# A change to a kernel

A Trainium2 kernel in raw Bass. Each change is traced through the code before it is run; then its result is given, and at the end why.

## The inputs

From the reference program:

~~~python
D_MODEL = 1024
BATCH = 1
SEQ = 512
DEPTH = 1
CONV_WIDTH = 512
CONV_KERNEL = 31
N_HEADS = 8
HEAD_K = 64
HEAD_V = 64
KEY_DIM = N_HEADS * HEAD_K
VAL_DIM = N_HEADS * HEAD_V
SHORT_CONV = 4
CHUNK = 64
N_GROUPS = 4
EXPERTS_PER_GROUP = 8
N_EXPERTS = N_GROUPS * EXPERTS_PER_GROUP
TOP_K = 2
D_EXPERT = 256
EPS = 1e-6
IN_SPLITS = (2 * CONV_WIDTH, KEY_DIM, KEY_DIM, VAL_DIM, VAL_DIM, N_HEADS, N_HEADS, D_MODEL, D_MODEL)
D_IN = 2 * CONV_WIDTH + 2 * KEY_DIM + 2 * VAL_DIM + 2 * N_HEADS + 2 * D_MODEL
kernel_name = 'hybrid_conformer_gdn_hiermoe'
_drawn_inputs = setup_inputs
def setup_inputs(seed: int = 0) -> dict:
    key = jax.random.key(seed)
    ks = jax.random.split(key, 24)
    L = DEPTH
    def nrm(k, shape, scale):
        return jax.random.normal(k, shape, dtype=jnp.float32) * scale
    def gain(k, shape):
        return 1.0 + 0.01 * jax.random.normal(k, shape, dtype=jnp.float32)
    dt = jnp.exp(jax.random.uniform(ks[12], (L, N_HEADS), minval=np.log(1e-3), maxval=np.log(1e-1)))
    return {
        'x': nrm(ks[0], (BATCH, SEQ, D_MODEL), 1.0),
        'norm_mix_gain': gain(ks[1], (L, D_MODEL)),
        'w_in': nrm(ks[2], (L, D_MODEL, D_IN), D_MODEL ** -0.5),
        'conv_dw_w': nrm(ks[3], (L, CONV_KERNEL, CONV_WIDTH), CONV_KERNEL ** -0.5),
        'conv_dw_b': nrm(ks[4], (L, CONV_WIDTH), 0.01),
        'conv_ln_gain': gain(ks[5], (L, CONV_WIDTH)),
        'conv_ln_bias': nrm(ks[6], (L, CONV_WIDTH), 0.01),
        'w_conv_out': nrm(ks[7], (L, CONV_WIDTH, D_MODEL), CONV_WIDTH ** -0.5),
        'gdn_conv_w': nrm(ks[8], (L, SHORT_CONV, 2 * KEY_DIM + VAL_DIM), SHORT_CONV ** -0.5),
        'gdn_a_log': jnp.log(jax.random.uniform(ks[9], (L, N_HEADS), minval=1.0, maxval=16.0)),
        'gdn_dt_bias': jnp.log(jnp.expm1(dt)),
        'gdn_norm_gain': gain(ks[10], (L, HEAD_V)),
        'w_gdn_out': nrm(ks[11], (L, VAL_DIM, D_MODEL), VAL_DIM ** -0.5),
        'w_out': nrm(ks[13], (L, D_MODEL, D_MODEL), D_MODEL ** -0.5),
        'norm_ffn_gain': gain(ks[14], (L, D_MODEL)),
        'w_router_group': nrm(ks[15], (L, D_MODEL, N_GROUPS), D_MODEL ** -0.5),
        'b_router_group': nrm(ks[16], (L, N_GROUPS), 0.01),
        'w_router_expert': nrm(ks[17], (L, D_MODEL, N_EXPERTS), D_MODEL ** -0.5),
        'b_router_expert': nrm(ks[18], (L, N_EXPERTS), 0.01),
        'w_expert_gate': nrm(ks[19], (L, N_EXPERTS, D_MODEL, D_EXPERT), D_MODEL ** -0.5),
        'w_expert_up': nrm(ks[20], (L, N_EXPERTS, D_MODEL, D_EXPERT), D_MODEL ** -0.5),
        'w_expert_down': nrm(ks[21], (L, N_EXPERTS, D_EXPERT, D_MODEL), D_EXPERT ** -0.5),
        'final_norm_gain': gain(ks[22], (D_MODEL,)),
    }
def setup_inputs(seed=0):
    import zlib
    import numpy as np
    out = dict(_drawn_inputs(seed))
    spreads = {}
    factors = {'norm_mix_gain': 3.958,
     'conv_dw_b': 3.702,
     'conv_ln_gain': 5.928,
     'conv_ln_bias': 6.505,
     'gdn_norm_gain': 3.866,
     'norm_ffn_gain': 3.301,
     'b_router_group': 5.264,
     'b_router_expert': 3.43,
     'final_norm_gain': 5.655}
    for name, (base, spread) in spreads.items():
        noise = np.random.default_rng([zlib.crc32(name.encode()), seed]).standard_normal(out[name].shape)
        drawn = base * np.exp(spread * noise) if base else spread * noise
        out[name] = __import__('jax').numpy.asarray(drawn.astype(out[name].dtype))
    for name, factor in factors.items():
        out[name] = (out[name] * factor).astype(out[name].dtype)
    return out
~~~

## The kernel

This version passes the check below. Parts that the changes do not touch are left out, as marked.

~~~python
from contextlib import ExitStack
import concourse.bass as bass
from concourse import mybir
F32 = mybir.dt.float32
FR = mybir.dt.float32r
I32 = mybir.dt.int32
ACT = mybir.ActivationFunctionType
ALU = mybir.AluOpType
AX = mybir.AxisListType
P = 128
EPS = 1e-6
NEG = -1e30
# ... lines 13 to 19 left out
    def tell(self, ins, name, by=1):
        ins.then_inc(self[name], by)
        self.count[name] = self.count.get(name, 0) + by
        return self.count[name]
def hybrid_layer(nc, a, out, h2_rows, y_rows, h2T_keep, CAP):
    _, T, D = a["x"].shape
    KT = D // P
    NT = T // P
# ... lines 28 to 32 left out
    DK = VD // H
    NP = H // 2
    ST = a["gdn_conv_w"].shape[1]
    NG = a["w_router_group"].shape[2]
    NE = a["w_router_expert"].shape[2]
    EG = NE // NG
# ... lines 39 to 50 left out
    NR = NG + NE
    NZ = 2 * T // P
    NO_ROW = 4096.0
# ... lines 54 to 57 left out
    with ExitStack() as ctx:
        S = Signals(nc, ctx)
        tell = S.tell
        def wait(eng, name, n):
            if not isinstance(n, int) or n > 0:
                eng.wait_ge(S[name], n)
        top = [0]
        ARENA = 52800
        row_idx = ctx.enter_context(nc.sbuf_tensor("row_idx", [P, 2, NE], I32))
# ... lines 67 to 91 left out
        R_UP = take(CF * (T + TAPS - 1))
        R_ACC = take(CF * T)
        R_TMP = take(4 * T)
        def parts(name, off, *shape, dt=FR):
# ... lines 96 to 98 left out
            with ExitStack() as below:
                if off > 0:
                    below.enter_context(nc.sbuf_tensor(f"{name}_below", [P, off], F32))
# ... lines 102 to 125 left out
        R_O2 = R_RING + 2 * WSLOT + 2 * D + KT * NR + 64 - NR
        heT_hi = parts("heT_hi", R_O2, KT, CAP)
        heT_lo = parts("heT_lo", R_O2 + KT * CAP, KT, CAP)
        R_E0 = R_TMP + 10 * NT * NE + NT * NR + 3 * NT * NG + NR + 2
# ... lines 130 to 197 left out
        sm = {n: at(take(NT), NT) for n in ("ss1", "r1", "ss2", "r2", "ss3", "r3", "gm", "gs", "gp", "m1", "m2", "w1",
                                            "w2", "tt", "p1", "p2", "s1", "s2", "v1", "v2", "ix", "mx")}
# ... lines 200 to 204 left out
        wr = at(R_S2 + 2 * D, KT, NR)
        NL = 64
        wr_wide = [at(R_S2 + 2 * D + k * NR, NL) for k in range(KT)]
        o2 = R_S2 + 2 * D + KT * NR + NL - NR
# ... lines 209 to 214 left out
        NRT = NT * NE
        def rte(i):
            return at(rt + i * NRT, NT, NE)
        lg = at(rt + 10 * NRT, NT, NR)
        le, oh1, oh2, pos, Mx, cov, rtmp, desc, rtmp2 = (rte(i) for i in range(9))
# ... lines 220 to 225 left out
        ridx = at(R_UP + NT * D, 2, NE)
        assert NT * D + 2 * NE <= CF * (2 * T + TAPS - 1)
        ohg = at(rt + 10 * NRT + NT * NR, NT, NG)
        dg = at(rt + 10 * NRT + NT * NR + NT * NG, NT, NG)
        rbias = at(rt + 10 * NRT + NT * NR + 2 * NT * NG, NR)
        descg = at(rt + 10 * NRT + NT * NR + 2 * NT * NG + NR, NT, NG)
        ovf = at(rt + 10 * NRT + NT * NR + 3 * NT * NG + NR, 2)
        e0 = rt + 10 * NRT + NT * NR + 3 * NT * NG + NR + 2
# ... lines 234 to 241 left out
        bank = [ctx.enter_context(nc.psum_tensor(f"bank{i}", [P, 512], F32))[:, :] for i in range(8)]
        def bc(ap, shape):
            return ap.to_broadcast(shape)
        def heads(v):
            return v.rearrange("p (h d) -> p h d", h=H)
        def per_head(s, c):
            return bc(s[:, c, :].unsqueeze(2), [P, H, DK])
        jobs = {}
# ... lines 250 to 293 left out
        def _(pe):
            used = [None] * 8
            nxt = [0]
            held = []
            def begin(name, freed_by, b=None):
                if b is None:
                    while nxt[0] % 8 in held:
                        nxt[0] += 1
                    b = nxt[0] % 8
                    nxt[0] += 1
                if used[b] is not None:
                    wait(pe, *used[b])
                used[b] = freed_by
                jobs[name] = [b, None, None]
                return bank[b]
            def end(ins, name, fam):
                n = tell(ins, fam)
                jobs[name][1:] = [fam, n]
            wait(pe, "consts", 2)
            held.extend(dw_bank)
            for k in range(KT):
                b = begin(("hT", k), ("h_lo", k + 1))
# ... lines 316 to 320 left out
                end(ins, ("hT", k), "setup_mm")
            b = begin("par", ("setup_ready", 1))
# ... lines 323 to 329 left out
            end(ins, "par", "setup_mm")
# ... lines 331 to 335 left out
            b = begin("abT", ("h_hi", KT + 2))
# ... lines 337 to 341 left out
            end(ins, "abT", "setup_mm")
            def proj(chunk, f, name, freed_by, fam):
                b = begin(name, freed_by)
# ... lines 345 to 350 left out
                end(ins, name, fam)
                jobs[("w", s)] = (fam, S.count[fam])
            def tok_tr(src, p, name, freed_by, fam):
                b = begin(name, freed_by)
                for c in range(NT):
                    ins = pe.transpose(b[:, c * P:(c + 1) * P], src[:, p, c * P:(c + 1) * P], ident)
                end(ins, name, fam)
# ... lines 358 to 360 left out
            for f in range(NP):
                proj("k", f, ("qkv", f), ("tap_done", f + 1), "qkv_mm")
                if f == 0:
                    b = begin("ab", ("setup_ready", 2))
# ... lines 365 to 368 left out
                    end(ins, "ab", "setup_mm")
            b = begin("gcum", ("gcum_ready", 2))
# ... lines 371 to 374 left out
            end(ins, "gcum", "setup_mm")
# ... lines 376 to 386 left out
            def zg_piece(i):
                if i == 0:
                    zb.extend(begin(("zg", c), ("zg_silu", c + 1)) for c in range(NT))
                    held.extend(jobs[("zg", c)][0] for c in range(NT))
# ... lines 391 to 393 left out
                for c in range(NT):
                    cs = slice(c * P, (c + 1) * P)
                    for kk in range(KT // NPC):
                        k = i * KT // NPC + kk
                        ins = split_product(zb[c][:], (h_hi[:, k, cs], h_lo[:, k, cs]), (wh[:, kk, :], wl[:, kk, :]),
                                            k == 0, k == KT - 1)
                    if i == NPC - 1:
                        end(ins, ("zg", c), "zg_mm")
                if i < NPC - 1:
                    tell(ins, "zg_mm")
                else:
                    del held[len(dw_bank):]
                jobs[("w", s)] = ("zg_mm", S.count["zg_mm"])
# ... lines 407 to 411 left out
            def prep(h):
                t, r = h // 2, slice(DK * (h % 2), DK * (h % 2) + DK)
                b = begin(("G", h), ("dec_ready", h + 1))
# ... lines 415 to 417 left out
                end(ins, ("G", h), "G_mm")
                b = begin(("KK", h), ("M_ready", h + 1))
# ... lines 420 to 422 left out
                end(ins, ("KK", h), "gram_mm")
                b = begin(("QK", h), ("qk_ready", h + 1))
# ... lines 425 to 427 left out
                end(ins, ("QK", h), "gram_mm")
            def row_copies(grp, pairs):
                for pr in pairs:
                    b = begin(("row", grp, pr), ("rec_mul", grp * (SB - 1) + min(2 * pr + 2, SB - 1)))
# ... lines 432 to 436 left out
                    end(ins, ("row", grp, pr), "gram_mm")
            def first_T(hh):
                for h in hh:
                    b = begin(("T0", h), ("T_init", h + 1))
# ... lines 441 to 443 left out
                    end(ins, ("T0", h), "gram_mm")
            def pairs_X(hh):
                for h in hh:
                    q = h % GRP
                    b = begin(("X4", h), ("X4_ready", h + 1))
# ... lines 449 to 452 left out
                    end(ins, ("X4", h), "gram_mm")
            def pairs_D(hh):
                for h in hh:
                    q = h % GRP
                    b = begin(("D4", h), ("T_ready", h + 1))
# ... lines 458 to 460 left out
                    end(ins, ("D4", h), "gram_mm")
            def pairs_U(hh):
                for h in hh:
                    b = begin(("U4", h), ("U_tr_ready", h + 1))
# ... lines 465 to 467 left out
                    end(ins, ("U4", h), "gram_mm")
            def join_X(hh, s):
                for h in hh:
                    q = h % GRP
                    b = begin(("X", h, s), (f"X{s}_ready", h + 1))
# ... lines 473 to 475 left out
                    for c in range(NT):
                        for lo in range(0, P, 2 * s):
                            J, I = slice(lo, lo + s), slice(lo + s, lo + 2 * s)
                            ins = pe.matmul(b[I, c * P + lo:c * P + lo + s], MT[J, h, c, I], Tm[J, q, c, J], start=True,
                                            stop=True)
                    end(ins, ("X", h, s), "gram_mm")
            def join_D(hh, s):
                for h in hh:
                    q = h % GRP
                    b = begin(("D", h, s), (f"U{s}_ready", h + 1))
                    wait(pe, f"X{s}_ready", h + 1)
                    if s == HP:
                        wait(pe, "U32_ready", h + 1)
                    for c in range(NT):
                        for lo in range(0, P, 2 * s):
                            J, I = slice(lo, lo + s), slice(lo + s, lo + 2 * s)
                            ins = pe.matmul(b[J, c * P + lo + s:c * P + lo + 2 * s], Xm[I, q, c, J], U[I, h, c, I],
                                            start=True, stop=True)
                        if s < HP:
                            J, I = slice(0, s), slice(s, 2 * s)
                            ins = pe.matmul(b[I, c * P:c * P + s], U[I, h, c, I], Xm[I, q, c, J], start=True, stop=True)
                    end(ins, ("D", h, s), "D_mm")
# ... lines 498 to 501 left out
            held.clear()
# ... lines 503 to 524 left out
            def o_tr(c):
                b = begin(("oT", c), ("oT_ready", c + 1))
# ... lines 527 to 529 left out
                end(ins, ("oT", c), "oT_tr")
            for c in range(NT):
                cs = slice(c * P, (c + 1) * P)
                if c > 0:
                    b = begin(("KS", c), ("st_ready", 2 * c - 1))
                    wait(pe, "S_ready", 2 * c)
                    for p in range(NP):
                        ins = pe.matmul(b[:, p * P:(p + 1) * P], kT[:, p, cs], Sst[:, p, :], start=True, stop=True)
                    end(ins, ("KS", c), "scan_mm")
                b = begin(("VN", c), ("vn_ready", c + 1))
# ... lines 540 to 546 left out
                end(ins, ("VN", c), "scan_mm")
                gate()
                if c > 0:
                    b = begin(("QS", c), ("st_ready", 2 * c))
                    for p in range(NP):
                        ins = pe.matmul(b[:, p * P:(p + 1) * P], qT[:, p, cs], Sst[:, p, :], start=True, stop=True)
                    end(ins, ("QS", c), "QS_mm")
                wait(pe, "vn_ready", c + 1)
                if c < NT - 1:
                    b = begin(("DS", c), ("S_ready", 2 * c + 2))
# ... lines 557 to 560 left out
                    end(ins, ("DS", c), "scan_mm")
                b = begin(("OV", c), ("ov_read", c + 1))
# ... lines 563 to 566 left out
                end(ins, ("OV", c), "OV_mm")
# ... lines 568 to 570 left out
            b = begin("mean", ("xc_ready", CF))
# ... lines 572 to 574 left out
            end(ins, "mean", "scan_mm")
# ... lines 576 to 578 left out
            b = begin("var", ("sd_ready", 1))
# ... lines 580 to 583 left out
            jobs["var"][1:] = ["var_mm", CF]
# ... lines 585 to 589 left out
            for m in range(KT):
                b = begin(("yc", m), ("yc_ready", m + 1))
                wait(pe, "b_lo", m + 1)
                for f in range(CF):
                    ins = split_product(b[:], (b_hi[m % 2][:, f, :], b_lo[m % 2][:, f, :]),
                                        (u_hi[:, f, :], u_lo[:, f, :]), f == 0, f == CF - 1)
                end(ins, ("yc", m), "yc_mm")
            n = cidx["wgo"]
            wait(pe, *arrived[n])
            wait(pe, "br_lo", CF + 1)
            for m in range(KT):
                b = begin(("yd", m), ("yc_ready", KT + m + 1))
                wait(pe, "b_lo", KT + m + 1)
                for f in range(NP):
                    ins = split_product(b[:], (b_hi[m % 2][:, f, :], b_lo[m % 2][:, f, :]),
                                        (o_hi[:, f, :], o_lo[:, :, f, :]), f == 0, f == NP - 1)
                end(ins, ("yd", m), "yd_mm")
            def h2_tile(c):
                for half in range(2):
                    b = begin(("h2T", c, half), ("h2T_ready", 2 * c + half + 1))
                    wait(pe, "h2_ready", c + 1)
                    for k in range(4):
                        ins = pe.transpose(b[:, k * P:(k + 1) * P],
# ... lines 613 to 621 stand in the diff
                wait(pe, "h2T_ready", 2 * c + 2)
# ... lines 623 to 629 stand in the diff
                    if c == 0:
                        wait(pe, *arrived[n])
                    b = begin(("wo", c, hf), ("x1_ready", c * NH2 + hf + 1))
                    for m in range(KT):
                        if hf == 0 and c == 0:
                            wait(pe, "y_ready", m + 1)
# ... lines 636 to 665 stand in the diff
                wait(pe, *used[b])
            def ex_tr(e, g, j):
                wait(pe, f"ld_h{j}", 16 * g + 16)
                wait(pe, "heT_hi", 2 * e)
                wait(pe, "heT_lo", 2 * e)
                for k in range(KT):
                    o = bank[k // 4][:, (k % 4) * CAP:(k % 4 + 1) * CAP]
                    ins = pe.transpose(o, hs[j][0:CAP, :].rearrange("p (q k) -> p k q", k=KT)[:, k, :],
                                       ident[0:CAP, 0:CAP])
                    if k % 4 == 3:
                        ins.then_inc(S["ex_tr"], 1)
            def ex_gu(e, g, j):
                wait(pe, "heT_lo", 2 * e + 2)
                wait(pe, "ex_sil", e - 1)
                wait(pe, "ex_hid", e - 1)
                for k in range(KT):
                    if k % KH == 0:
                        wait(pe, "w_glo", 2 * e + 1 + k // KH)
                    ins = split_product(bank[2 + j % 2][0:CAP, :], (heT_hi[:, k, :], heT_lo[:, k, :]),
                                        (gu_hi[j % 2][:, :, k, :], gu_lo[j][:, :, k, :]), k == 0, k == KT - 1)
                ins.then_inc(S["ex_gu"], 1)
# ... lines 687 to 693 left out
            def ex_dn(e, g, j):
# ... lines 695 to 697 left out
                for hf in range(NH2):
                    for m in range(JE):
                        dh, dl = (w[:, m, hf * HALF:(hf + 1) * HALF] for w in (dn_hi, dn_lo[j]))
                        ins = split_product(bank[6 + hf][0:CAP, :], (hidT_hi[:, m, :], hidT_lo[:, m, :]), (dh, dl),
                                            m == 0, m == JE - 1)
                    ins.then_inc(S["ex_d0" if hf == 0 else "ex_d1"], 1)
# ... lines 704 to 723 left out
            with pe.If(fv > 0):
                with pe.Fori(0, NE) as e:
# ... lines 726 to 733 left out
                    for c in range(NT):
                        for hf in range(NH2):
                            if c == 0 and hf == 0:
                                pe.wait_ge(S["ov_hid"], e * JE + JE + 1)
                            pe.wait_ge(S["ov_acc"], e * 2 * NT + c * NH2 + hf + 1)
                            for m in range(JE):
                                ins = pe.matmul(bank[2][:], ohid[:, m, c * P:(c + 1) * P],
                                                wd[0][:, m, hf * HALF:(hf + 1) * HALF], start=(m == 0),
                                                stop=(m == JE - 1))
                            ins.then_inc(S["ov_d"], 1)
        def ready(eng, name):
            b, fam, n = jobs[name]
            wait(eng, fam, n)
            return bank[b]
        @block.sync
        def _(sp):
# ... lines 750 to 753 left out
            for dst, name in ((alog, "gdn_a_log"), (dtb, "gdn_dt_bias")):
                sp.dma_start(dst, a[name][0].partition_broadcast(P)).then_inc(S["ld_small"], 16)
# ... lines 756 to 782 left out
            wait(sp, *jobs[("QS", NT - 1)][1:])
# ... lines 784 to 803 left out
            sp.dma_start(wr[:, :, 0:NG], a["w_router_group"][0].rearrange("(p k) n -> p k n", k=KT)).then_inc(S["ld_part2"], 16)
            sp.dma_start(wr[:, :, NG:NR], a["w_router_expert"][0].rearrange("(p k) n -> p k n", k=KT)).then_inc(S["ld_part2"], 16)
# ... lines 806 to 847 left out
        def _(gp):
            n_chain = [0]
            def link(ins):
                n_chain[0] += 1
                ins.then_inc(S["pool_chain"], 1)
                gp.wait_ge(S["pool_chain"], n_chain[0])
            link(gp.memset(ones, 1.0))
            gp.memset(mean_w, 1.0 / CW).then_inc(S["consts"], 1)
            def sel(dst, src, pattern, base, cm, op=ALU.is_ge, fill=0.0):
                return gp.affine_select(out=dst, in_=src, compare_op=op, fill=fill, base=base, pattern=pattern,
                                        channel_multiplier=cm)
            sel(ident, ones, [[1, P]], 0, -1, ALU.is_equal).then_inc(S["consts"], 1)
# ... lines 860 to 874 left out
            def lo_part(s):
                gp.wait_ge(S["w_hi"], s + 1)
                gp.tensor_tensor(as_raw(w_lo[pslot(s)], s), raw(s), as_raw(w_hi[pslot(s)], s).bitcast(F32), ALU.subtract)\
# ... lines 878 to 891 left out
            def pair_mask(h):
# ... lines 893 to 896 left out
                gp.tensor_tensor(Xm[:, h % GRP, :, :], MT[:, h, :, :], bc(pair_m.unsqueeze(1), [P, NT, P]), ALU.mult)\
                    .then_inc(S["BT_ready"], 1)
            wait(gp, "zg_mm", NPC - 1 + NT)
            gp.tensor_copy(pick.rearrange("p k (b s) -> p k b s", s=SB),
                           bc(ident.rearrange("p (b k) -> p k b", k=SB)[:, 0:SB - 1, :].unsqueeze(3), [P, SB - 1, NB, SB]))\
# ... lines 902 to 912 left out
            for i in range(CF):
                gp.wait_ge(S["br_hi"], i + 1)
                gp.tensor_tensor(u_lo[:, i, :], acc[:, i, :], u_hi[:, i, :].bitcast(F32), ALU.subtract)\
# ... lines 916 to 919 left out
            gp.tensor_tensor(o_lo, vtok.rearrange("p c (f n) -> p c f n", f=NP),
                             o_hi.bitcast(F32).rearrange("p f (c n) -> p c f n", c=NT), ALU.subtract).then_inc(S["br_lo"], 1)
            for i in range(2 * KT):
                gp.wait_ge(S["b_hi"], i + 1)
                gp.tensor_tensor(b_lo[i % 2], branch_raw(i), b_hi[i % 2].bitcast(F32), ALU.subtract)\
# ... lines 925 to 929 left out
            gp.dma_start(rbias[:, 0:NG], a["b_router_group"][0].partition_broadcast(P)).then_inc(S["ld_rbias"], 16)
            gp.dma_start(rbias[:, NG:NR], a["b_router_expert"][0].partition_broadcast(P)).then_inc(S["ld_rbias"], 16)
            gp.memset(at(o2 - (NL - NR), NL - NR), 0.0).then_inc(S["rconst"], 1)
            gp.iota(desc, [[0, NT], [-1, NE]], NE, 0, allow_small_or_imprecise_dtypes=True).then_inc(S["rconst"], 1)
            gp.iota(descg, [[0, NT], [-1, NG]], NG, 0, allow_small_or_imprecise_dtypes=True).then_inc(S["rconst"], 1)
# ... lines 935 to 939 left out
            gp.wait_ge(S["idx_ready"], 1)
            gp.wait_ge(S["st_h2"], 16 * NT)
            gp.wait_ge(S["zeroed"], 16 * NZ)
            def gather(e):
                if e >= NHS:
                    wait(gp, "ex_tr", 2 * (e - NHS) + 2)
                gp.indirect_dma_start(out=hs[e % NHS][0:CAP, :], out_offset=None, in_=h2_rows,
                                      in_offset=bass.IndirectOffsetOnAxis(ap=row_idx[0:CAP, 0, e:e + 1], axis=0),
                                      bounds_check=T - 1, oob_is_err=False).then_inc(S[f"ld_h{e % NHS}"], 16)
            def scatter(e):
                gp.wait_ge(S["ex_y"], 2 * e + 2)
                gp.indirect_dma_start(out=y_rows, in_=ysb[e % 2][0:CAP, :], in_offset=None,
                                      out_offset=bass.IndirectOffsetOnAxis(ap=row_idx[0:CAP, 1, e:e + 1], axis=0),
# ... lines 953 to 962 left out
        def _(act):
            def copy(dst, src, fam, **kw):
                return tell(act.activation(dst, src, ACT.Copy, **kw), fam)
            for c in range(NT):
                act.wait_ge(S[f"ld_x{c}"], 16)
                act.activation(at(R_QK + c * D, D), xs[:, c, :], ACT.Square,
                               accum_out=sm["ss1"][:, c:c + 1]).then_inc(S["ss"], 1)
# ... lines 970 to 972 left out
                act.activation(sm["ss1"][:, c:c + 1], sm["ss1"][:, c:c + 1], ACT.Sqrt, scale=1.0 / D,
# ... lines 974 to 977 left out
            def hi_part(s):
                wait(act, *arrived[s // NPC])
                if slot_user(s) is not None:
                    wait(act, *jobs[("w", slot_user(s))])
# ... lines 982 to 997 left out
            def silu_out(f):
                dst = (kT, qT, vT)[f // NP][:, f % NP, :]
                act.wait_ge(S["tap_done"], f + 1)
                tell(act.activation(dst, cacc[f % 3], ACT.Silu), "silu_ready")
# ... lines 1002 to 1086 left out
            def join_X(hh, s):
                for h in hh:
                    src = chunks_of(ready(act, ("X", h, s)))
                    for lo in range(0, P, 2 * s):
                        J, I = slice(lo, lo + s), slice(lo + s, lo + 2 * s)
                        ins = act.activation(Xm[I, h % GRP, :, J], src[I, :, J], ACT.Copy)
                        if lo + 2 * s == P:
                            tell(ins, f"X{s}_ready")
            def join_T(hh, s):
                for h in hh:
                    src = chunks_of(ready(act, ("D", h, s)))
                    J, I = slice(0, s), slice(s, 2 * s)
# ... lines 1099 to 1125 left out
            done = [0]
            def more(n):
                done[0] += n
                gate(done[0])
# ... lines 1130 to 1178 left out
                for half in range(2):
                    tell(act.activation(h2T[:, 4 * half:4 * half + 4, c * P:(c + 1) * P],
                                        ready(act, ("h2T", c, half)).rearrange("p (k n) -> p k n", k=4), ACT.Copy),
                         "h2T_ready")
            for c in range(NT):
                act.wait_ge(S["x1_ready"], NH2 * (c + 1))
                if c > 0:
                    act.wait_ge(S["ss"], NT + c)
                act.activation(junk, x1[:, c, :], ACT.Square, accum_out=sm["ss2"][:, c:c + 1]).then_inc(S["ss"], 1)
                act.wait_ge(S["ss"], NT + c + 1)
                act.activation(sm["ss2"][:, c:c + 1], sm["ss2"][:, c:c + 1], ACT.Sqrt, scale=1.0 / D,
                               bias=epsb).then_inc(S["rms"], 1)
                if c > 0:
                    h2T_copy(c - 1)
            h2T_copy(NT - 1)
            def gu_hi_half(e, g, j, half):
                wait(act, f"ld_g{j}", 32 * (g + 1))
                wait(act, "ex_gu", e - 1)
                ks = slice(half * KH, (half + 1) * KH)
                act.activation(gu_hi[j % 2][:, :, ks, :], wgu[j][:, :, ks, :], ACT.Copy)\
                    .then_inc(S["w_ghi"], 1)
# ... lines 1200 to 1208 stand in the diff
                    wait(act, "ex_tr", 2 * e + half + 1)
                    act.activation(heT_hi[:, half * KH:(half + 1) * KH, :],
                                   bank[half][:, 0:KH * CAP].rearrange("p (k n) -> p k n", k=KH), ACT.Copy)\
                        .then_inc(S["heT_hi"], 1)
            def ex_silu(e, g, j):
                wait(act, "ex_gu", e + 1)
                wait(act, "ex_hid", e)
                act.activation(sil[0:CAP, :], bank[2 + j % 2][0:CAP, 0:DE], ACT.Silu).then_inc(S["ex_sil"], 1)
            def dn_hi_part(e, g, j):
                wait(act, f"ld_d{j}", 16 * (g + 1))
                wait(act, "ex_d1", e)
                act.activation(dn_hi, wd[j], ACT.Copy).then_inc(S["w_dhi"], 1)
            def hidT_copy(e, g, j):
                wait(act, "ex_ht", e + 1)
                act.activation(hidT_hi, bank[4][:, 0:JE * CAP].rearrange("p (m n) -> p m n", m=JE), ACT.Copy)\
                    .then_inc(S["hidT_hi"], 1)
            def ex_y(e, g, j):
                for hf in range(NH2):
                    wait(act, f"ex_d{hf}", e + 1)
                    if hf == 0:
                        wait(act, f"st_y{j % 2}", 32 * g + 16 * (j // 2))
                    act.activation(ysb[j % 2][0:CAP, hf * HALF:(hf + 1) * HALF], bank[6 + hf][0:CAP, :], ACT.Copy)\
# ... lines 1231 to 1248 left out
            act.wait_ge(S["idx_ready"], 1)
# ... lines 1250 to 1265 left out
            for c in range(NT):
# ... lines 1267 to 1269 left out
                act.activation(at(R_UP, D), x1[:, c, :], ACT.Square, accum_out=sm["ss3"][:, c:c + 1]).then_inc(S["ss"], 1)
                act.wait_ge(S["ss"], 2 * NT + c + 1)
                act.activation(sm["r3"][:, c:c + 1], sm["ss3"][:, c:c + 1], ACT.Sqrt, scale=1.0 / D,
                               bias=epsb).then_inc(S["rms"], 1)
        @block.vector
        def _(v):
            n_chain = [0]
            def link(ins):
                n_chain[0] += 1
                ins.then_inc(S["dve_chain"], 1)
                v.wait_ge(S["dve_chain"], n_chain[0])
            TT, TS, STT = v.tensor_tensor, v.tensor_scalar, v.scalar_tensor_tensor
            link(v.memset(epsb, EPS))
            v.memset(epsb64, EPS * DK).then_inc(S["eps_ready"], 1)
            for c in range(NT):
                v.wait_ge(S["norms"], c + 1)
                link(v.reciprocal(sm["r1"][:, c:c + 1], sm["ss1"][:, c:c + 1]))
                TS(xs[:, c, :], xs[:, c, :], sm["r1"][:, c:c + 1], None, ALU.mult).then_inc(S["xs_ready"], 1)
            v.wait_ge(S["ld_small"], 96)
            for k in range(KT):
                src = ready(v, ("hT", k))
                v.wait_ge(S["h_hi"], k + 1)
                tell(STT(out=h_lo[:, k, :], in0=src[:], scalar=g1[:, k:k + 1], in1=h_hi[:, k, :].bitcast(F32),
                         op0=ALU.mult, op1=ALU.subtract), "h_lo")
            v.wait_ge(S["h_hi"], KT + 1)
            TT(ab_lo, wab, ab_hi.bitcast(F32), ALU.subtract).then_inc(S["h_lo"], 1)
            for s in range(NPC):
                v.wait_ge(S["w_hi"], s + 1)
                TT(as_raw(w_lo[pslot(s)], s), raw(s), as_raw(w_hi[pslot(s)], s).bitcast(F32), ALU.subtract)\
# ... lines 1299 to 1303 left out
            def dw(n):
                for _ in range(n):
# ... lines 1306 to 1311 left out
                    if t == 0:
                        if i >= 2:
                            v.wait_ge(S["dw_done"], i - 1)
                        ins = TS(into, upad[:, i, 0:T], par[:, o:o + 1], par[:, o + TAPS:o + TAPS + 1], ALU.mult,
                                 ALU.add)
                    else:
                        v.wait_ge(S["dw_step"], n_tap[0] - 1 if t < TAPS - 1 else n_tap[0])
                        ins = STT(out=into, in0=upad[:, i, t:t + T], scalar=par[:, o + t:o + t + 1],
                                  in1=prev, op0=ALU.mult, op1=ALU.add)
# ... lines 1321 to 1325 left out
            def conv(f):
# ... lines 1327 to 1332 left out
                link(TS(y, src[:], par[:, w0 + ST - 1:w0 + ST], None, ALU.mult))
                for t in range(1, ST):
                    ins = STT(out=y[:, t:], in0=src[:, 0:T - t], scalar=par[:, w0 + ST - 1 - t:w0 + ST - t], in1=y[:, t:],
                              op0=ALU.mult, op1=ALU.add)
# ... lines 1337 to 1355 left out
            tell(TT(y_sp, absb[:, :, H:2 * H], bc(dtb.unsqueeze(1), [P, NT, H]), ALU.add), "y_sp")
            v.wait_ge(S["y_sp"], 1)
            link(TS(sp_b, y_sp, 0.0, None, ALU.max))
            v.wait_ge(S["sp"], 4)
            link(TT(sp_b, sp_b, sp_a, ALU.add))
            v.wait_ge(S["sp"], 1)
            link(TS(sp_b, sp_b, -1.0, None, ALU.mult))
            TT(gt, sp_b, bc(alog.unsqueeze(1), [P, NT, H]), ALU.mult).then_inc(S["y_sp"], 1)
            def sumsq(n, dst, p):
                v.wait_ge(S["sq_ready"], n + 1)
                tell(v.tensor_reduce(dst[:, :, 2 * p:2 * p + 2], sq[n % 2], AX.X, ALU.add), "ss_done")
# ... lines 1367 to 1373 left out
            tell(TT(kds, glast, gcum, ALU.subtract), "gcum_ready")
# ... lines 1375 to 1387 left out
            for r in range(2):
                rs = slice(DK * r, DK * r + DK)
# ... lines 1390 to 1399 left out
            link(v.tensor_reduce(eye_c, ident.rearrange("p (b s) -> p s b", s=SB), AX.X, ALU.add))
            for p in range(NP):
                src = ready(v, ("vtok", p))
                tell(TT(vtok[:, :, p * P:(p + 1) * P].rearrange("p c (h d) -> p c h d", h=2),
                        src.rearrange("p (c h d) -> p c h d", c=NT, h=2),
                        bc(nk[:, :, 2 * p:2 * p + 2].unsqueeze(3), [P, NT, 2, DK]), ALU.mult), "vtok_ready")
# ... lines 1406 to 1414 left out
            def own_blocks(grp):
                m = MT[:, grp * GRP:(grp + 1) * GRP, :, :].rearrange("p h c n -> p (h c) n")
                wait(v, "M_ready", (grp + 1) * GRP)
                for b in range(NB):
                    blk_b = m[:, :, b * SB:(b + 1) * SB]
                    if b == 0:
                        link(TS(own[0], blk_b, blk[:, 0:1], None, ALU.mult))
                    else:
                        ins = STT(out=own[0], in0=blk_b, scalar=blk[:, b:b + 1], in1=own[0], op0=ALU.mult, op1=ALU.add)
                        link(ins) if b < NB - 1 else ins.then_inc(S["own_ready"], 1)
            def recursion(grp):
# ... lines 1426 to 1428 left out
                link(v.tensor_copy(inv, bc(eye_c.unsqueeze(1), [P, HG, SB])))
                for k in range(SB - 1):
# ... lines 1431 to 1433 left out
                    tell(TT(prod[:, :, 0:n], row[:, :, k + 1:], bc(inv[:, :, k:k + 1], [P, HG, n]), ALU.mult), "rec_mul")
                    v.wait_ge(S["rec_mul"], grp * (SB - 1) + k + 1)
                    ins = TT(inv[:, :, k + 1:], inv[:, :, k + 1:], prod[:, :, 0:n], ALU.subtract)
                    link(ins) if n > 1 else ins.then_inc(S["rec_done"], 1)
            def pairs_T(hh):
                for h in hh:
                    src = ready(v, ("D4", h)).rearrange("p (c n) -> p c n", c=NT)
                    t = Tm[:, h % GRP, :, :]
                    tell(TT(t, t, src, ALU.subtract), "T_ready")
            def join_U(hh, s):
                for h in hh:
                    src = ready(v, ("D", h, s)).rearrange("p (c n) -> p c n", c=NT)
                    for lo in range(0, P, 2 * s):
                        J, I = slice(lo, lo + s), slice(lo + s, lo + 2 * s)
                        ins = TS(U[J, h, :, I], src[J, :, I], -1.0, None, ALU.mult)
# ... lines 1449 to 1472 left out
            for c in range(NT):
                if c > 0:
# ... lines 1475 to 1477 left out
                    TT(rbuf, vtok[:, c, :], rbuf, ALU.subtract).then_inc(S["r_ready"], 1)
# ... lines 1479 to 1487 left out
                if c < NT - 1:
# ... lines 1489 to 1491 left out
                    for r in range(2):
                        rs = slice(DK * r, DK * r + DK)
                        dst = Sst[rs, :, DK * r:DK * r + DK]
                        if c > 0:
                            link(TT(dst, dst, bc(gls[rs, c, :].unsqueeze(2), [DK, NP, DK]), ALU.mult))
                            tell(TT(dst, dst, src[rs, :, DK * r:DK * r + DK], ALU.add), "S_ready")
                        else:
                            v.wait_ge(S["consts"], 7)
                            tell(v.tensor_copy(dst, src[rs, :, DK * r:DK * r + DK]), "S_ready")
                src = ready(v, ("OV", c))
                if c > 0:
                    v.wait_ge(S["st_ready"], 2 * c)
                    tell(TT(o_t, o_t, src[:], ALU.add), "ov_read")
# ... lines 1505 to 1514 left out
                v.tensor_reduce(oss[:, c, :], heads(o_s), AX.X, ALU.add).then_inc(S["oss"], 1)
            output(NT - 1)
            m = ready(v, "mean")
            for i in range(CF):
                tell(TT(acc[:, i, :], acc[:, i, :], m[:], ALU.subtract), "xc_ready")
# ... lines 1520 to 1527 left out
                tell(TT(yT[:, m_, :], yT[:, m_, :], src[:], ALU.mult), "yc_ready")
            for m_ in range(KT):
                src = ready(v, ("yd", m_))
                tell(TT(sig[1][:, m_, :], sig[1][:, m_, :], src[:], ALU.mult), "yc_ready")
                v.wait_ge(S["yc_ready"], KT + m_ + 1)
                TT(yT[:, m_, :], yT[:, m_, :], sig[1][:, m_, :], ALU.add).then_inc(S["y_ready"], 1)
            v.wait_ge(S["ld_part2"], 64)
            v.wait_ge(S["yc_mm"], KT)
            for c in range(NT):
                v.wait_ge(S[f"ld_x{c}"], 32)
                for hf in range(NH2):
                    src = ready(v, ("wo", c, hf))
                    xx = x1[:, c, hf * HALF:(hf + 1) * HALF]
                    tell(TT(xx, xx, src[:], ALU.add), "x1_ready")
                v.wait_ge(S["rms"], c + 1)
                link(v.reciprocal(sm["r2"][:, c:c + 1], sm["ss2"][:, c:c + 1]))
                v.wait_ge(S["x1_ready"], NH2 * (c + 1))
                STT(out=h2[:, c, :], in0=x1[:, c, :], scalar=sm["r2"][:, c:c + 1], in1=gain2, op0=ALU.mult,
                    op1=ALU.mult).then_inc(S["h2_ready"], 1)
            def gu_lo_half(e, g, j, half):
                wait(v, "w_ghi", 2 * e + 1 + half)
# ... lines 1549 to 1580 stand in the diff
                        .then_inc(S["codes"], 1)
            TT(sm["tt"], sm["m2"], sm["m1"], ALU.subtract).then_inc(S["route_dif"], 1)
            v.wait_ge(S["route_exp"], 1)
            link(v.tensor_reduce(sm["gs"], dg, AX.X, ALU.add))
            v.wait_ge(S["route_exp"], 2)
            link(TS(sm["gp"], sm["tt"], 1.0, None, ALU.add))
            link(TT(sm["gp"], sm["gp"], sm["gs"], ALU.mult))
            link(v.reciprocal(sm["w1"], sm["gp"]))
# ... lines 1589 to 1596 stand in the diff
                link(TT(tmp, oh, pos, ALU.mult))
                link(v.tensor_reduce(sm[pr], tmp, AX.X, ALU.add))
                for c in range(NT):
                    ins = TS(row_of[:, r, c, :], rank_row, sm[pr][:, c:c + 1], None, ALU.is_equal)
                    if c == NT - 1:
                        ins.then_inc(S["M_onehot"], 1) if r == 1 else link(ins)
                    else:
# ... lines 1604 to 1614 stand in the diff
                vr = f"v{r + 1}"
                link(TT(sm["mx"], sm[w], sm[vr], ALU.mult))
                link(TT(sm["ix"], sm[w], sm["mx"], ALU.subtract))
                link(v.tensor_copy(sm[w], sm["mx"]))
                if r == 0:
                    link(TT(cov, oh, col("ix", NE), ALU.mult))
                else:
                    link(TT(rtmp, oh, col("ix", NE), ALU.mult))
                    link(TT(cov, cov, rtmp, ALU.add))
# ... lines 1624 to 1629 stand in the diff
                    wait(v, "heT_hi", 2 * e + half + 1)
                    ks = slice(half * KH, (half + 1) * KH)
                    TT(heT_lo[:, ks, :], bank[half][:, 0:KH * CAP].rearrange("p (k n) -> p k n", k=KH),
                       heT_hi[:, ks, :].bitcast(F32), ALU.subtract).then_inc(S["heT_lo"], 1)
            def ex_hid(e, g, j):
                wait(v, "ex_sil", e + 1)
                wait(v, "ex_ht", e)
                TT(hid[0:CAP, :], sil[0:CAP, :], bank[2 + j % 2][0:CAP, DE:2 * DE], ALU.mult).then_inc(S["ex_hid"], 1)
            def dn_lo_part(e, g, j):
                wait(v, "w_dhi", e + 1)
                TT(dn_lo[j], wd[j], dn_hi.bitcast(F32), ALU.subtract).then_inc(S["w_dlo"], 1)
            def hidT_rest(e, g, j):
                wait(v, "hidT_hi", e + 1)
                TT(hidT_lo, bank[4][:, 0:JE * CAP].rearrange("p (m n) -> p m n", m=JE), hidT_hi.bitcast(F32), ALU.subtract)\
                    .then_inc(S["hidT_lo"], 1)
            def trip(g, first=False, last=False):
                for j in range(UN):
                    e = g * UN + j
                    ex_hid(e, g, j)
                    if not (last and j == UN - 1):
                        g1, j1 = (g, j + 1) if j < UN - 1 else (g + 1, 0)
                        heT_rest(e + 1, g1, j1)
                        gu_lo_half(e + 1, g1, j1, 1)
                    hidT_rest(e, g, j)
                    dn_lo_part(e, g, j)
                    if not (last and j >= UN - 2):
                        g2, j2 = (g, j + 2) if j < UN - 2 else (g + 1, j + 2 - UN)
                        gu_lo_half(e + 2, g2, j2, 0)
            gu_lo_half(1, 0, 1, 0)
# ... lines 1659 to 1665 left out
            with v.If(fv > 0):
# ... lines 1667 to 1672 left out
                with v.Fori(0, NE) as e:
# ... lines 1674 to 1677 left out
                    for c in range(NT):
                        for hf in range(NH2):
                            v.wait_ge(S["ov_d"], e * 2 * NT + c * NH2 + hf + 1)
                            xx = x1[:, c, hf * HALF:(hf + 1) * HALF]
                            ins = STT(out=xx, in0=bank[2][:], scalar=cov[:, c, 0:1], in1=xx, op0=ALU.mult, op1=ALU.add)
                            ins.then_inc(S["ov_acc"], 1)
                    v.tensor_copy(rtmp[:, :, 0:NE - 1], cov[:, :, 1:NE]).then_inc(S["ov_shift"], 1)
                    v.wait_ge(S["ov_shift"], e * 2 + 2)
                    v.tensor_copy(cov[:, :, 0:NE - 1], rtmp[:, :, 0:NE - 1]).then_inc(S["ov_shift"], 1)
# ... lines 1687 to 1690 left out
            def final(c):
                v.wait_ge(S["rms"], NT + c + 1)
                link(v.reciprocal(sm["gm"][:, c:c + 1], sm["r3"][:, c:c + 1]))
                STT(out=x1[:, c, :], in0=x1[:, c, :], scalar=sm["gm"][:, c:c + 1], in1=gain3, op0=ALU.mult,
                    op1=ALU.mult).then_inc(S["out_ready"], 1)
            for c in range(NT):
                v.wait_ge(S[f"ld_x{c}"], 48)
                for r in range(2):
                    ins = STT(out=x1[:, c, :], in0=gath[c][:, r, :], scalar=sm[f"w{r + 1}"][:, c:c + 1], in1=x1[:, c, :],
                              op0=ALU.mult, op1=ALU.add)
# ... lines 1701 to 1711 left out
CAP = 96
# ... lines 1713 to 1730 left out
~~~

## The check

Each version is built for the chip and then run in the instruction-level simulator with its race detector on. The run must end, and the outputs must be finite and agree with the reference within bounds. A version can fail by a data race, a semaphore race, a deadlock, NaN or inf, wrong values, a read of memory that it has not written, or a refusal by the build. The simulator fills memory that was never written with NaN and refuses most reads of bytes that still belong to an earlier tile.

## Change 1, to the kernel above

~~~diff
--- before.py
+++ after.py
@@ -613,9 +613,10 @@
                                            h2[:, c, :].rearrange("p (q k) -> p k q", k=KT)[:, 4 * half + k, :], ident)
                     end(ins, ("h2T", c, half), "route_mm")
             def logits_tile(c):
+                if c in (0, NT - 1):
+                    begin("logits", ("routed", 1 + c // (NT - 1)))
+                    held.append(jobs["logits"][0])
                 if c == 0:
-                    begin("logits", ("routed", 1))
-                    held.append(jobs["logits"][0])
                     wait(pe, "ld_part2", 64)
                     wait(pe, "rconst", 1)
                 b = bank[jobs["logits"][0]]
@@ -623,7 +624,7 @@
                 for k in range(KT):
                     ins = pe.matmul(b[:, c * NL:(c + 1) * NL], h2T[:, k, c * P:(c + 1) * P], wr_wide[k],
                                     start=(k == 0), stop=(k == KT - 1))
-                end(ins, "logits", "route_mm")
+                jobs[("logits", c)] = [jobs["logits"][0], "route_mm", tell(ins, "route_mm")]
             for c in range(NT):
                 for hf in range(NH2):
                     n = cidx[f"wo{hf}"]
@@ -636,30 +637,27 @@
                         ins = pe.matmul(b[:], yT[:, m, c * P:(c + 1) * P], at(place[n], KT, HALF)[:, m, :], start=(m == 0),
                                         stop=(m == KT - 1))
                     end(ins, ("wo", c, hf), "wo_mm")
-                if c > 0:
-                    h2_tile(c - 1)
-                if c > 1:
-                    logits_tile(c - 2)
+                    if c > 0:
+                        (h2_tile, logits_tile)[hf](c - 1)
             h2_tile(NT - 1)
-            logits_tile(NT - 2)
             logits_tile(NT - 1)
             held.clear()
-            b = begin("rank", ("routed", 2))
-            wait(pe, "M_onehot", 1)
+            b = begin("rank", ("routed", 3))
+            wait(pe, "M_onehot", 2)
             hot = Mx.rearrange("p c n -> p (c n)")
             pe.matmul(b[:, 0:NT * NE], triu_s, hot, start=True, stop=False)
             for d in range(1, NT):
                 ins = pe.matmul(b[:, d * NE:NT * NE], ones, hot[:, 0:(NT - d) * NE], start=False, stop=(d == NT - 1))
             end(ins, "rank", "route_mm")
             b = begin("rows", ("idx_ready", 1))
-            wait(pe, "M_onehot", 2)
+            wait(pe, "M_onehot", 3)
             for i in range(2 * NT):
                 ins = pe.matmul(b[0:CAP, 0:2 * NE], row_of[:, i // NT, i % NT, :],
                                 codes[:, i // NT, i % NT, :, :].rearrange("p a b -> p (a b)"), start=(i == 0),
                                 stop=(i == 2 * NT - 1))
             end(ins, "rows", "route_mm")
             b = begin("flag", ("flag_ready", 1))
-            wait(pe, "route_dif", 3)
+            wait(pe, "route_dif", 4)
             ins = pe.matmul(b[0:1, 0:1], ones[:, 0:1], ovf[:, 0:1], start=True, stop=True)
             end(ins, "flag", "route_mm")
             for b in range(8):
@@ -1200,9 +1198,9 @@
             act.wait_ge(S["wo_mm"], 2 * NT)
             gu_hi_half(0, 0, 0, 0)
             gu_hi_half(0, 0, 0, 1)
-            act.wait_ge(S["route_dif"], 1)
+            act.wait_ge(S["route_dif"], 2)
             act.activation(dg, dg, ACT.Exp).then_inc(S["route_exp"], 1)
-            act.wait_ge(S["route_dif"], 2)
+            act.wait_ge(S["route_dif"], 3)
             act.activation(sm["tt"], sm["tt"], ACT.Exp).then_inc(S["route_exp"], 1)
             def heT_copy(e, g, j):
                 for half in range(2):
@@ -1549,32 +1547,38 @@
                 ks = slice(half * KH, (half + 1) * KH)
                 TT(gu_lo[j][:, :, ks, :], wgu[j][:, :, ks, :], gu_hi[j % 2][:, :, ks, :].bitcast(F32), ALU.subtract)\
                     .then_inc(S["w_glo"], 1)
-            gu_lo_half(0, 0, 0, 0)
-            gu_lo_half(0, 0, 0, 1)
             v.wait_ge(S["ld_rbias"], 32)
             v.wait_ge(S["rconst"], 6)
-            src = ready(v, "logits")
-            tell(TT(lg, src[:, 0:NT * NL].rearrange("p (c n) -> p c n", c=NT)[:, :, 0:NR], bc(rbias.unsqueeze(1), [P, NT, NR]),
-                    ALU.add), "routed")
-            v.wait_ge(S["routed"], 1)
-            def col(s, n):
-                return bc(sm[s].unsqueeze(2), [P, NT, n])
-            def first_max(dst, x, n, dsc, mx):
-                link(v.tensor_reduce(sm[mx], x, AX.X, ALU.max))
-                link(TT(dst, x, col(mx, n), ALU.is_equal))
-                link(TT(dst, dst, dsc, ALU.mult))
-                link(v.tensor_reduce(sm["ix"], dst, AX.X, ALU.max))
-                link(TT(dst, dst, col("ix", n), ALU.is_equal))
-            glog, elog = lg[:, :, 0:NG], lg[:, :, NG:NR]
-            first_max(ohg, glog, NG, descg, "gm")
-            TT(dg, glog, col("gm", NG), ALU.subtract).then_inc(S["route_dif"], 1)
-            link(TS(ohg, ohg, -NEG, NEG, ALU.mult, ALU.add))
-            link(TT(le.rearrange("p c (g e) -> p c g e", g=NG), elog.rearrange("p c (g e) -> p c g e", g=NG),
-                    bc(ohg.unsqueeze(3), [P, NT, NG, EG]), ALU.add))
-            first_max(oh1, le, NE, desc, "m1")
-            link(STT(out=rtmp, in0=oh1, scalar=4 * NEG, in1=le, op0=ALU.mult, op1=ALU.add))
-            first_max(oh2, rtmp, NE, desc, "m2")
-            TT(Mx, oh1, oh2, ALU.add).then_inc(S["M_onehot"], 1)
+            def route(c0, c1):
+                n = c1 - c0
+                cs = slice(c0, c1)
+                def col(s, w):
+                    return bc(sm[s][:, cs].unsqueeze(2), [P, n, w])
+                def first_max(dst, x, w, dsc, mx):
+                    link(v.tensor_reduce(sm[mx][:, cs], x, AX.X, ALU.max))
+                    link(TT(dst, x, col(mx, w), ALU.is_equal))
+                    link(TT(dst, dst, dsc[:, cs], ALU.mult))
+                    link(v.tensor_reduce(sm["ix"][:, cs], dst, AX.X, ALU.max))
+                    link(TT(dst, dst, col("ix", w), ALU.is_equal))
+                src = ready(v, ("logits", c1 - 1))
+                l = lg[:, cs, :]
+                done = tell(TT(l, src[:, c0 * NL:c1 * NL].rearrange("p (c n) -> p c n", c=n)[:, :, 0:NR],
+                               bc(rbias.unsqueeze(1), [P, n, NR]), ALU.add), "routed")
+                v.wait_ge(S["routed"], done)
+                glog, elog = l[:, :, 0:NG], l[:, :, NG:NR]
+                first_max(ohg[:, cs], glog, NG, descg, "gm")
+                TT(dg[:, cs], glog, col("gm", NG), ALU.subtract).then_inc(S["route_dif"], 1)
+                link(TS(ohg[:, cs], ohg[:, cs], -NEG, NEG, ALU.mult, ALU.add))
+                link(TT(le[:, cs].rearrange("p c (g e) -> p c g e", g=NG), elog.rearrange("p c (g e) -> p c g e", g=NG),
+                        bc(ohg[:, cs].unsqueeze(3), [P, n, NG, EG]), ALU.add))
+                first_max(oh1[:, cs], le[:, cs], NE, desc, "m1")
+                link(STT(out=rtmp[:, cs], in0=oh1[:, cs], scalar=4 * NEG, in1=le[:, cs], op0=ALU.mult, op1=ALU.add))
+                first_max(oh2[:, cs], rtmp[:, cs], NE, desc, "m2")
+                TT(Mx[:, cs], oh1[:, cs], oh2[:, cs], ALU.add).then_inc(S["M_onehot"], 1)
+            def col(s, w):
+                return bc(sm[s].unsqueeze(2), [P, NT, w])
+            route(0, NT - 1)
+            route(NT - 1, NT)
             for r, oh in enumerate((oh1, oh2)):
                 for q in range(2):
                     TT(codes[:, r, :, q, :], oh, bc(code_c[:, q, r, :].unsqueeze(2), [P, NT, NE]), ALU.mult)\
@@ -1589,8 +1593,8 @@
             link(TT(sm["w2"], sm["w1"], sm["tt"], ALU.mult))
             src = ready(v, "rank")
             tell(v.tensor_copy(pos.rearrange("p a b -> p (a b)"), src[:, 0:NT * NE]), "routed")
-            v.wait_ge(S["routed"], 2)
-            v.wait_ge(S["M_onehot"], 1)
+            v.wait_ge(S["routed"], 3)
+            v.wait_ge(S["M_onehot"], 2)
             v.wait_ge(S["codes"], 4)
             for r, oh in enumerate((oh1, oh2)):
                 tmp, pr = (rtmp, rtmp2)[r], f"p{r + 1}"
@@ -1604,11 +1608,6 @@
                         link(ins)
             TS(sm["v1"], sm["p1"], float(CAP), None, ALU.is_lt).then_inc(S["codes"], 1)
             TS(sm["v2"], sm["p2"], float(CAP), None, ALU.is_lt).then_inc(S["codes"], 1)
-            src = ready(v, "rows")
-            o = src[0:CAP, 0:2 * NE].rearrange("p (a b) -> p a b", a=2)
-            link(TS(ridx[0:CAP], o, 0.0, NO_ROW, ALU.is_equal, ALU.mult))
-            link(STT(out=ridx[0:CAP], in0=o, scalar=-1.0, in1=ridx[0:CAP], op0=ALU.add, op1=ALU.add))
-            v.tensor_copy(row_idx[0:CAP, :, :], ridx[0:CAP]).then_inc(S["idx_ready"], 1)
             link(v.tensor_copy(ovf[:, 1:2], ones[:, 0:1]))
             v.wait_ge(S["codes"], 6)
             for r, (oh, w) in enumerate(((oh1, "w1"), (oh2, "w2"))):
@@ -1624,6 +1623,13 @@
             link(TT(sm["mx"], sm["v1"], sm["v2"], ALU.add))
             link(TS(sm["mx"], sm["mx"], -1.0, 2.0, ALU.mult, ALU.add))
             v.tensor_reduce(ovf[:, 0:1], sm["mx"], AX.X, ALU.add).then_inc(S["route_dif"], 1)
+            src = ready(v, "rows")
+            o = src[0:CAP, 0:2 * NE].rearrange("p (a b) -> p a b", a=2)
+            link(TS(ridx[0:CAP], o, 0.0, NO_ROW, ALU.is_equal, ALU.mult))
+            link(STT(out=ridx[0:CAP], in0=o, scalar=-1.0, in1=ridx[0:CAP], op0=ALU.add, op1=ALU.add))
+            v.tensor_copy(row_idx[0:CAP, :, :], ridx[0:CAP]).then_inc(S["idx_ready"], 1)
+            gu_lo_half(0, 0, 0, 0)
+            gu_lo_half(0, 0, 0, 1)
             tell(v.tensor_copy(flag_i[0:1, 0:1], ready(v, "flag")[0:1, 0:1]), "flag_ready")
             def heT_rest(e, g, j):
                 for half in range(2):
~~~

### Trace

1. Hunks in order.
- PE `logits_tile`: `begin("logits", ...)` at c=0 and c=3 (NT=4), two held banks, freed by `routed` 1 and 2. Each tile now has its own job `("logits", c)`.
- PE loop: `h2_tile(c-1)` after `wo(c,0)`, `logits_tile(c-1)` after `wo(c,1)`. `rank` is freed by `routed` 3. Waits become `M_onehot` 2 and 3, and `route_dif` 4.
- ACT: `route_dif` waits become 2 and 3.
- DVE: `gu_lo_half(0,...)` moves after `idx_ready`. Routing is split into `route(0,3)` and `route(3,4)`.
- DVE: `routed` 3 and `M_onehot` 2 waits; the `rows` to `row_idx` block moves behind the `cov`/`ovf` work.

2. PE order against ACT and DVE. The stream is wo00, wo01, wo10, h2T(0), wo11, logits0, wo20, h2T(1), wo21, logits1, wo30, h2T(2), wo31, logits2, h2T(3), logits3. Can logits0 block for ever? It waits `h2T_ready` 2. ACT does `h2T_copy(0)` after Square(1), which waits `x1_ready` 4, needing wo11. That matmul is issued before logits0. `h2_tile(0)` sits before wo11 and waits `h2_ready` 1; DVE gives it after `x1_ready` 2 and `rms` 1, which need only wo00 and wo01.
Middle trip c=2: `h2_tile(1)` needs `h2_ready` 2, hence wo11 and `rms` 2, and ACT reaches that Sqrt before its blocking copy. logits1 waits `h2T_ready` 4, whose copy follows `x1_ready` 6, from wo21, already issued. Last: logits2 waits 6, after `x1_ready` 8 from wo31; logits3 waits 8, after `h2_tile(3)`. No cycle forms.

3. Banks, counted relative to the first one. wo00:0, wo01:1, wo10:2, h2T(0):3,4, wo11:5, logits A:6, wo20:7, h2T(1):0,1, wo21:2, wo30:3, h2T(2):4,5, skip held 6, wo31:7, h2T(3):0,1, logits B:2, then after `held.clear()` rank:3, rows:4, flag:5. The reuse waits are `x1_ready` 1,2 for h2T(1), `x1_ready` 3 for wo21, `h2T_ready` 1 for wo30, `h2T_ready` 2 and `x1_ready` 4 for h2T(2), `x1_ready` 5 for wo31, `h2T_ready` 3,4 for h2T(3), `x1_ready` 6 for B. All are produced by work ahead of the waiter. Rank waits `x1_ready` 7.
Does DVE read A while PE writes it? After logits2, PE writes only 0, 1, 2, 3, 4, 5, so A is quiet. B is read after logits3, and rank goes to 3. The bank collision rule of the Trainium skill's PSUM page is met.

4. Accumulation bits. In A, each of tiles 0 to 2 has its own start at k=0 and completes before the next begins. The start clears bits and leaves data, so earlier columns survive. B holds only tile 3 at columns 192:256. `route(3,4)` reads `src[:, 192:256]` through job `("logits",3)`, bank B; `route(0,3)` reads 0:192 through `("logits",2)`, bank A. The names and slices agree.

5. `route_mm` counts: h2T 1,2; logits0 3; 4,5; 6; 7,8; 9; 10,11; 12; rank 13; rows 14; flag 15. `ready` uses the recorded counts. The TensorE page says matmuls complete in program order, so each count means all earlier ones are done.

6. Is `jobs["logits"]` read elsewhere? It now keeps `[b, None, None]`. The printed readers, such as `bank[jobs["logits"][0]]`, need only the bank. SP lines 806 to 847 are left out and cannot be judged.

7. Semaphore counts. `routed`: 1 and 2 from the two routes, 3 from the `pos` copy; `v.wait_ge(S["routed"], done)` uses the returned count. Banks A, B and rank are freed by 1, 2, 3. `route_dif`: dg slices give 1 and 2, `tt` 3, `ovf` 4; ACT waits 2 before Exp of all `dg`, 3 before `tt`, PE waits 4. `M_onehot`: 1 and 2 from the `Mx` slices, 3 from the last `row_of` write. PE waits 2 before `hot` and 3 before rows; DVE waits 2 before reusing the one-hots. All increments come from one in-order engine. `codes` remains 4 then 6.

8. Data chain inside `route`. `lg` slice is waited by `routed`; each `first_max` step is linked, including the last. `dg` is unlinked, but DVE only reads `lg` afterwards. `ohg`, `le`, `oh1`, `rtmp`, `oh2` are linked before their readers. `desc[:, cs]` and `descg[:, cs]` come under `rconst` 6, waited before both routes. `bc(sm[s][:, cs].unsqueeze(2), [P, n, w])` has shape [128,3,w] or [128,1,w], matching. The later outer `col` is full width. `sm["tt"]` reads `m1`, `m2` written with link in both routes.

9. `route(0,3)` now runs while PE and ACT handle tile 3 of h2 and h2T. Can its outputs lie over those? Apart from the small `sm` columns, it writes `lg`, `ohg`, `dg`, `le`, one-hots, `rtmp`, `Mx`, all in the `rt` block. Pool fills `desc` and `descg` in that same block, and DMA fills `rbias` there, without being ordered by logits in the printed code. `R_E0` places the block at R_TMP: 1280+144+48+36+2 = 1510 words out of 4T = 2048. That keeps it inside R_TMP, while `ridx` at R_UP + NT*D suggests h2 at R_UP. The ACT junk write of tile 3 is ahead of `h2T_ready` 6 on the same queue, waited through `ss`. The base addresses of h2T and junk are in left-out lines.

10. logits0 waits `ld_part2` 64 and `rconst` 1 earlier. DVE already waits `ld_part2` 64 before its first x1 add, so that load cannot hang on a later wo. `rconst` 1 comes after Pool's `b_lo` loop; Pool lines 925 to 928 are left out. From what is printed it depends on `b_hi`, branch loads and Pool's earlier waits, such as `zg_mm` and `br_hi`.

11. The moved `rows` block. Before, `ready(v,"rows")` held back the writes of `ovf`, `cov`, `rtmp`. Now those may overlap PE's reads of `row_of` and `codes`. Those hold 768 and 512 words; `codes` is written while `oh1`, `oh2`, `Mx`, `desc` live in the rt slots, so four free contiguous slots there do not exist, and the named slots `cov` and `rtmp` are separate. Their definitions are in lines 220 to 225, unprinted. `Mx` is safe since rank was waited for. `ridx` uses its own words, and `row_idx` still precedes `idx_ready`. PE flag waits `route_dif` 4, issued before DVE waits rows, so no cycle arises.

12. The moved `gu_lo_half(0,...)` waits `w_ghi` 1 and 2, from ACT before its Exp waits. Its input `gu_hi[0]` is next written for expert 2, which waits `ex_gu` 1; that needs `w_glo` 2. `w_glo` is still 1, 2 before `gu_lo_half(1,0,1,0)`. The gathers starting after `idx_ready` no longer imply this work is done, but PE's final `wait(pe, *used[b])` includes `flag_ready` 1, which follows it on DVE.
Its output was formerly written before routing and read after, so it cannot overlay routing temporaries.

13. Weighing. No printed line breaks. The riskiest access is DVE writing `cov`/`rtmp` during the rows matmul, closed by `rte(i)` giving separate slots, with `codes` and `row_of` unprinted. Next is early routing beside tile 3, closed by the second bank from `begin("logits", ...)` at c=3. The forecast is a pass.

Verdict before the run: it passes the check (chance of passing: 82 in 100).

### Result

The version passed the check. It also gave the right result on a Trainium2 chip.

## Why change 1 passed

A near version failed with a data race:

~~~text
PsumBankConflict: PSUM bank conflict (core 0): PE WRITE(bank7) and the earlier DVE READ(bank7) both use PSUM bank 7, partitions 0-31, and nothing orders them: the earlier instruction is DVE instruction #452 and engine PE is only synchronized with DVE instructions through #451.
Prior Instruction I-6143 : DVE TensorTensor wait:S[route_mm]>=9 out=[dt.float32@arena_set+48504:[[52800, 128], [1, 108]]] in=[dt.float32@bank7_set:[[512, 128], [64, 3], [1, 36]], dt.float32@arena_set+48680:[[52800, 128], [0, 3], [1, 36]]] op=AluOpType.add  update:S[routed]++1
[cut]
~~~

From that version to this one:

~~~diff
--- before.py
+++ after.py
@@ -614,7 +614,8 @@
                     end(ins, ("h2T", c, half), "route_mm")
             def logits_tile(c):
+                if c in (0, NT - 1):
+                    begin("logits", ("routed", 1 + c // (NT - 1)))
+                    held.append(jobs["logits"][0])
                 if c == 0:
-                    begin("logits", ("routed", 2))
-                    held.append(jobs["logits"][0])
                     wait(pe, "ld_part2", 64)
                     wait(pe, "rconst", 1)
~~~

The easiest place to break is the overlap of DVE's `route(0, NT - 1)` with PE's work on the last tile. DVE may start once `("logits", 2)` is counted, `route_mm` 9, and PE is free to go on to tile 3.

The line that keeps this safe is `if c in (0, NT - 1):` before `begin("logits", ...)`. At c=3 it takes a second bank, so the last tile's matmuls do not touch the bank DVE is reading. The first bank stays in `held` until `held.clear()`, and its next user must wait for `routed` 1.

The near version called `begin` only at c=0, so all four tiles shared one bank. Its message shows DVE's add waiting `S[route_mm]>=9`, reading `[64, 3], [1, 36]` of bank7 and writing 108 values, which is tiles 0 to 2. The PE write is not named in the printed part, but the printed order leaves only tile 3's logits matmuls: the bank is held until `held.clear()`, `rank`, `rows` and `flag` take other banks, and the experts come after `wait(pe, *used[b])`. It uses other columns, but the message counts the whole bank with partitions 0-31. The PSUM page gives the same rule: two engines collide per bank and quadrant even at disjoint columns. The page also says the colliding reader mostly gets wrong data on a chip; the near version on a chip is not run. The passing version was right on the chip.

The trace in hindsight. The forecast was right. Step 3 decided it, with tiles 0 to 2 in one bank and tile 3 in another; step 5's count of 9 matches the message.

Step 3, "PE writes only 0, 1, 2, 3, 4, 5", holds up to the flag matmul, which is what its question needs. The experts later write other banks too, such as `bank[6 + hf]`, and `wait(pe, *used[b])` over eight banks orders them.

Step 8, "DVE only reads `lg` afterwards": true of each route's own `lg` slice, but it leaves out that DVE later reads `dg` for `sm["gs"]`, after `route_exp` 1.

Step 11, `codes` written "while ... `desc` live": false; its last printed read is in `first_max(oh2...)`, before `codes`. The conclusion that four free contiguous slots do not exist falls with it: by the printed code the slots of `cov`, `rtmp`, `desc` and `rtmp2` are adjacent and hold nothing live when `codes` is written.

Steps 9, 10 and 11 rested partly on left-out lines. The pass shows no race there in the simulator; the chip run adds a right result.

To carry over. When a change lets one engine read the early columns of a PSUM bank while TensorE still has later tiles to write, check that those tiles go to another bank (or at least another quadrant), or that their write waits for the read; disjoint columns do not help.
